# Two-layer latent and context block with delta-rule, attention and Fourier mixing

A Trainium2 kernel in Tile, and a series of changes to it. Each change is traced through the code, then its result is given.

The kernel runs two layers over two latent blocks of 512 columns and one context block of 256, projecting normalized activations with TensorE from weights split into a high and a low part. A gated delta-rule branch builds chunk matrices, inverts their 32 by 32 diagonal blocks in dn_solve and scans them in both directions, as generators that are advanced between pieces of projection, Fourier and attention work. Attention is a loop over tiles in layer: queries, scores and attend are staggered, and attend writes its share of the yt tiles, which are later split and used as matmul operands. Tiles come from tagged pools in SBUF, PSUM and DRAM, with fixed slot counts in SBUF and PSUM, and Tile derives the semaphores from the recorded accesses.

## The inputs

The reference program's inputs, by name, type and shape:

~~~text
x: float32 [1, 1024, 1024]
c: float32 [1, 1024]
ctx: float32 [1, 256, 1024]
c_ctx: float32 [1024]
norm1_g: float32 [2, 1024]
norm2_g: float32 [2, 1024]
w_ada: float32 [2, 1024, 6144]
b_ada: float32 [2, 6144]
w_in: float32 [2, 1024, 2320]
dn_conv_w: float32 [2, 3, 768]
dn_A_log: float32 [2, 2, 4]
dn_dt_bias: float32 [2, 2, 4]
dn_norm_g: float32 [2, 64]
ga_q_norm: float32 [2, 64]
ga_k_norm: float32 [2, 64]
wa_q_norm: float32 [2, 64]
wa_k_norm: float32 [2, 64]
wa_sink: float32 [2, 4]
w_out: float32 [2, 1024, 1024]
w_ffn_gate: float32 [2, 1024, 2816]
w_ffn_up: float32 [2, 1024, 2816]
w_ffn_down: float32 [2, 2816, 1024]
~~~

## The kernel

This version passes the check below. Parts that the changes do not touch are left out, as marked.

~~~python
import math
from contextlib import ExitStack
from itertools import chain
import numpy as np
import concourse.bass as bass
import concourse.tile as tile
from concourse import mybir
F32 = mybir.dt.float32
F32R = mybir.dt.float32r
BF16 = mybir.dt.bfloat16
AF = mybir.ActivationFunctionType
ALU = mybir.AluOpType
AX = mybir.AxisListType
PSUM = bass.MemoryType.PSUM
DRAM = bass.MemoryType.DRAM
D = 1024
SEQ = 1024
CTX = 256
L = 2
HID = 2816
NHID = HID // 128
EPS = 1e-6
NB = (512, 512, 256)
CT = 2
PN1, PN2, PBA, PCV, PDG, PDT, PAL, PSK, NPAR = 0, 8, 16, 64, 82, 83, 91, 99, 103
CID, CTF, CTR, CBK, CON, CTL, CRP, NCST = 0, 128, 256, 384, 512, 640, 768, 1536
BID, BDN, BWA, NBCST = 0, 128, 256, 640
TABLES = {AF.Silu: "silu_and_others", AF.Exp: "natural_log_exp_and_others", AF.Ln: "natural_log_exp_and_others"}
CFG = dict(u4=21, z4=4, o4=2, y4=3, u8=2, w=8, s2=6, k1=4)
class Kern:
    def __init__(self, ctx, tc, ins, out, dbg=None):
# ... lines 32 to 35 left out
        self.pool = ctx.enter_context(tc.tile_pool(name="sb", bufs=1))
        self.pp = ctx.enter_context(tc.tile_pool(name="ps", bufs=1, space=PSUM))
        self.dp = ctx.enter_context(tc.tile_pool(name="dr", bufs=1, space=DRAM))
# ... lines 39 to 42 left out
    def nm(self, s):
        self.n += 1
        return f"{s}_{self.n}"
    def one(self, shape, dt=F32, name="c"):
        n = self.nm(name)
        return self.pool.tile(shape, dt, name=n, tag=n, bufs=1)
    def t(self, tag, shape, dt=F32, bufs=None):
        return self.pool.tile(shape, dt, name=self.nm(tag), tag=tag, bufs=bufs or self.bufs.get(tag, 2))
    def u8(self, dt=F32, name="u8"):
        return self.t("u8", [128, 2048], dt)
    def s2(self, dt=F32):
        return self.t("s2", [128, 512], dt)
    def u4(self, dt=F32):
        return self.t("u4", [128, 1024], dt)
    def z4(self, dt=F32):
        return self.t("z4", [128, 1024], dt)
    def k1(self, dt=F32):
        return self.t("k1", [128, 256], dt)
    def w(self, dt=F32):
        return self.t("w", [128, 1088], dt)
    def dram(self, shape):
        n = self.nm("d")
        return self.dp.tile(shape, F32, name=n, tag=n)
    def ps(self):
        return self.pp.tile([128, 512], F32, name=self.nm("b1"), tag="b1", bufs=5)
    def d1(self):
        return self.pp.tile([128, 512], F32, name=self.nm("d1"), tag="d1", bufs=1)
    def d2(self):
        return self.pp.tile([128, 2, 512], F32, name=self.nm("d2"), tag="d2", bufs=1)
    def tap(self, name, ap):
        if name in self.dbg:
            a = ap.bitcast(F32) if ap.dtype == F32R else ap
            self.S.dma_start(out=self.dbg[name], in_=a)
    def act(self, out, in_, f, **kw):
        s = TABLES.get(f)
        if s is None:
            return self.A.activation(out, in_, f, **kw)
        if s != self.table:
            m = self.A.preload_act_table_set(s)
            for o in self.since:
                self.after(m, o)
            self.table, self.marker, self.since = s, m, []
        i = self.A.activation(out, in_, f, **kw)
        self.after(i, self.marker)
        self.since.append(i)
        return i
    def after(self, i, o):
        self.tc.add_manual_dep(i.ins, o.ins.name, mybir.DependencyInfo(
            mybir.DependencyClass.NoSync, mybir.DependencyReason.DATA), reason="table set")
    def inorder(self, group):
        if self.group:
            self.after(group[0], self.group[-1])
        self.group = group
    def tt(self, out, a, b, op, eng=None):
        return (eng or self.V).tensor_tensor(out=out, in0=a, in1=b, op=op)
    def stt(self, out, a, s, b, o0, o1):
        return self.V.scalar_tensor_tensor(out=out, in0=a, scalar=s, in1=b, op0=o0, op1=o1)
    def mm(self, out, l, r, start=True, stop=True):
        return self.T.matmul(out, l, r, start=start, stop=stop)
    def split(self, src, hi, lo, lo_eng=None):
        self.A.copy(hi, src)
        self.tt(lo, src, hi.bitcast(F32), ALU.subtract, lo_eng)
    def wload(self, src, n, lo_eng=None):
        raw, hi, lo = self.w(), self.w(F32R), self.w(F32R)
        self.last = self.S.dma_start(out=raw[:, :n], in_=src)
        self.split(raw[:, :n], hi[:, :n], lo[:, :n], lo_eng or self.G)
        return hi, lo
    def consts(self):
        i = self.ins
        self.cst = self.one([128, NCST])
        self.S.dma_start(out=self.cst, in_=i["cst"])
        self.bcst = self.one([128, NBCST], BF16)
        self.S.dma_start(out=self.bcst, in_=i["bcst"])
        c = self.cst
        self.ident = c[:, CID:CID + 128]
        self.tri = [c[:, CTF:CTF + 128], c[:, CTR:CTR + 128]]
        self.blk = c[:, CBK:CBK + 128]
        self.ones = c[:, CON:CON + 128]
        self.rope = c[:, CRP:CRP + 768].rearrange("p (t z i) -> p t z i", t=8, z=3)
        self.tri64 = c[:, CTL:CTL + 128].rearrange("p (d i) -> p d i", d=2)
        self.identb = self.bcst[:, BID:BID + 128]
        self.mdn = self.bcst[:, BDN:BDN + 128].rearrange("p (d i) -> p d i", d=2).unsqueeze(2).broadcast_to([128, 2, 4, 64])
        self.mwa = self.bcst[:, BWA:BWA + 384]
        self.identr, self.sel = self.one([128, 128], F32R), self.one([128, 128], F32R)
        self.A.copy(self.identr, self.ident)
        self.G.memset(self.sel.bitcast(F32), 0.0)
        self.G.memset(self.sel[0:12].bitcast(F32), 1.0)
        self.msk = self.one([64, 4])
        self.tt(self.msk, self.ident[0:64, 0:4], self.ident[0:64, 4:8], ALU.add)
        self.tt(self.msk, self.msk, self.ident[0:64, 8:12], ALU.add)
        self.nmr = [self.one([128, 64], F32R) for _ in range(3)]
        self.st = [self.one([128, 2, 2, 128]) for _ in range(2)]
        for z in [n.bitcast(F32) for n in self.nmr] + self.st:
            self.G.memset(z, 0.0)
        self.nn = 0
        self.par = []
        for l in range(L):
            p = self.one([128, NPAR])
            self.S.dma_start(out=p, in_=i["par"][l])
            self.par.append(p)
        cc = self.one([128, 16])
        self.S.dma_start(out=cc, in_=i["cc"])
        self.cs = self.one([128, 8, 32])
        self.V.memset(self.cs, 0.0)
        self.act(self.cs[:, :, 0:2], cc.rearrange("p (k r) -> p k r", r=2), AF.Silu)
        self.eps, self.ln8 = self.one([128, 1]), self.one([128, 1])
        self.V.memset(self.eps, EPS)
        self.V.memset(self.ln8, -math.log(8.0))
        self.nea = []
        for l in range(L):
            n = self.one([128, 8])
            self.act(n, self.par[l][:, PAL:PAL + 8], AF.Exp)
            self.V.tensor_scalar(out=n, in0=n, scalar1=-1.0, scalar2=None, op0=ALU.mult)
            self.nea.append(n)
        self.sk8, self.nsk8 = [], []
        for l in range(L):
            n = self.one([128, 4])
            self.V.tensor_scalar(out=n, in0=self.par[l][:, PSK:PSK + 4], scalar1=8.0, scalar2=None, op0=ALU.mult)
            self.sk8.append(n)
            n = self.one([128, 4])
            self.V.tensor_scalar(out=n, in0=self.sk8[-1], scalar1=-1.0, scalar2=None, op0=ALU.mult)
            self.nsk8.append(n)
        self.mod = [self.one([128, 2, 6, 8]) for _ in range(L)]
        self.am = [self.one([128, 2, 2, 8]) for _ in range(L)]
# ... lines 167 to 191 left out
    def act_tiles(self, blk, dt=F32, tags=None):
        n = NB[blk]
        per = 1024 // n
        ts = [self.t((tags or {}).get(j, "u4"), [128, 1024], dt).rearrange("p (k n) -> p k n", n=n) for j in range(8 // per)]
        return [ts[k // per][:, k % per, :] for k in range(8)], ts
    def xload(self, blk, src, after=None):
        x, ts = self.act_tiles(blk, tags=({0: "z4", 1: "z4", 2: "o4", 3: "o4"}, {}, {0: "z4", 1: "z4"})[blk])
        for j, t in enumerate(ts):
            s = src["ctxT"][j] if blk == CT else src["xT"][blk, j]
            d = self.S.dma_start(out=t, in_=s.rearrange("p (k n) -> p k n", n=NB[blk]))
            if after:
                self.after(d, after)
        return x
    def norm(self, x, blk, l, which, h):
# ... lines 206 to 228 left out
        for k in range(8):
# ... lines 230 to 233 left out
            yield
    def fm(self, ps, w, x, ks=range(8), first=True, last=True):
        wh, wl = w
        xh, xl = x
        ks = list(ks)
        out = []
        for j, k in enumerate(ks):
            a, b = first and j == 0, last and j == len(ks) - 1
            out.append(self.mm(ps, wh(k), xh(k), a, False))
            out.append(self.mm(ps, wh(k), xl(k), False, False))
            out.append(self.mm(ps, wl(k), xh(k), False, b))
        return out
    def wk(self, w, cols=128):
        return tuple((lambda k, v=t[:, :8 * cols].rearrange("p (k c) -> p k c", c=cols): v[:, k, :]) for t in w)
# ... lines 248 to 296 left out
    def proj_fm(self, l, m, blks, h, evict):
        w = self.wk(self.wload(self.ins["wdn"][l, m], 1024, self.V if CT in blks and m % 2 else self.G))
        for b in blks:
            ps = self.ps()[:, :NB[b]]
            self.fm(ps, w, (lambda k: h[b][0][k], lambda k: h[b][1][k]))
            evict(b, ps)
    def proj_tm(self, l, g, blks, h, evict, ab=(), bg=None):
        cols = 272 if g == 0 else 256
        src = self.ins["wt0"][l] if g == 0 else self.ins["wt"][l, g - 1]
        ws = [self.wload(src[kh], 4 * cols, self.V if CT in blks and kh else self.G) for kh in range(2)]
        ws = [[t[:, :4 * cols].rearrange("p (k c) -> p k c", c=cols) for t in w] for w in ws]
        for b in blks:
            n = 16 if b in ab else cols
            for j in range(NB[b] // 128):
                ps = self.ps()[:, :n]
                sl = slice(j * 128, (j + 1) * 128)
                for k in range(8):
                    wh, wl = ws[k // 4][0][:, k % 4, :n], ws[k // 4][1][:, k % 4, :n]
# ... lines 315 to 321 left out
    def dn_new(self, lat, l, with_o):
# ... lines 323 to 328 left out
            vt = {b: self.u4().rearrange("p (a n) -> p a n", a=2) for b in range(2)}
            s.kqb = lambda a, b: kq[a, b]
            s.vtb = lambda a, b: vt[b][:, a, :]
        else:
            kq = self.u4().rearrange("p (a j n) -> p a j n", a=2, j=2)
            vv = self.u4()
            vt = vv[:, :512].rearrange("p (a n) -> p a n", a=2)
            s.o4 = [vv[:, 512:].rearrange("p (t c) -> p t c", c=256)]
            S = self.u4().rearrange("p (d s i) -> p d s i", d=2, i=64)
            s.S = [S[:, d] for d in range(2)]
            s.kqb = lambda a, b: kq[:, a]
            s.vtb = lambda a, b: vt[:, a, :]
        s.kq = lambda a, t: s.kqb(a, t // 4 if lat else CT)[:, :, (t % 4) * 128:(t % 4 + 1) * 128]
        s.dr = [self.dram([128, 2, 768]) for _ in range(s.T)]
        s.edge = {}
        s.zd = self.dram([2, 4, 4 * s.T, 1024])
        return s
    def blocks(self):
        for d in range(2):
            for q in range(4):
                yield d, q, slice(32 * q, 32 * q + 32), slice(32 * (q % 2), 32 * (q % 2) + 32)
    def dn_conv(self, s, m, b, ps):
        n, a = NB[b], m % 2
        dst = s.vtb(a, b) if m < 2 else s.kqb(a, b)[:, 1 if m < 4 else 0, :]
        w = self.par[s.l][:, PCV + 3 * m:PCV + 3 * m + 3]
        self.act(dst, ps, AF.Copy, scale=w[:, 1:2])
        self.stt(dst[:, 1:n], ps[:, 0:n - 1], w[:, 0:1], dst[:, 1:n], ALU.mult, ALU.add)
        self.stt(dst[:, 0:n - 1], ps[:, 1:n], w[:, 2:3], dst[:, 0:n - 1], ALU.mult, ALU.add)
        if b == 0:
            e = self.t("edge", [128, 1], bufs=4)
            self.V.tensor_copy(e, ps[:, n - 1:n])
            s.edge[m] = (e, dst)
            return
        if b == 1:
            e, d0 = s.edge.pop(m)
            self.stt(dst[:, 0:1], e, w[:, 0:1], dst[:, 0:1], ALU.mult, ALU.add)
            self.stt(d0[:, 511:512], ps[:, 0:1], w[:, 2:3], d0[:, 511:512], ALU.mult, ALU.add)
            self.act(d0, d0, AF.Silu)
        self.act(dst, dst, AF.Silu)
    def dn_l2(self, s, a, j, b):
        n = NB[b]
        x = s.kqb(a, b)[:, j, :]
        z = self.z4()
        sq, rs = z[:, :n], z[:, 512:512 + n]
        self.tt(sq, x, x, ALU.mult, self.G)
# ... lines 374 to 378 left out
    def dn_gates(self, s):
        T, par = s.T, self.par[s.l]
        ab = s.ab[:, :T, :]
        sm = lambda tag: self.t(tag, [128, 8, 8])[:, :T, :]
        tmp = lambda: self.k1()[:, :T * 16].rearrange("p (t c) -> p t c", c=16)
        bc = lambda ap: ap.unsqueeze(1).broadcast_to([128, T, 8])
        u = tmp()
        self.tt(u[:, :, 0:8], ab[:, :, 0:8], bc(par[:, PDT:PDT + 8]), ALU.add)
        self.V.tensor_scalar(out=u[:, :, 8:16], in0=ab[:, :, 8:16], scalar1=-1.0, scalar2=None, op0=ALU.mult)
        e = tmp()
        self.act(e, u, AF.Abs)
        self.act(e, e, AF.Exp, scale=-1.0)
        self.act(e, e, AF.Ln, bias=1.0)
        self.stt(u, u, 0.0, e, ALU.max, ALU.add)
        G = sm("g_g")
# ... lines 394 to 400 left out
        def steps(x, d, c):
            x = x[:, :2 * T]
            return (x if d == 0 else x[:, ::-1])[:, c::2]
# ... lines 404 to 413 left out
        for c in range(2):
# ... lines 415 to 418 left out
            for e in range(2):
                r = slice(64 * e, 64 * e + 64)
                for d in range(2):
                    self.act(steps(s.GE[r, :, d, :], d, c), v[r, :, d, :, e], AF.Exp)
    def dn_decay(self, s, t):
        zt = self.z4()
        gt, dc = zt[:, :512], zt[:, 512:]
        g4 = gt.rearrange("p (d h i) -> p d h i", d=2, h=4)
        self.tt(g4, s.G[:, t, :].rearrange("p (d h) -> p d h", d=2).unsqueeze(3).broadcast_to([128, 2, 4, 64]),
                self.tri64.unsqueeze(2).broadcast_to([128, 2, 4, 64]), ALU.mult, self.G)
        ps = self.d1()
        self.mm(ps, self.blk, gt, True, False)
        self.mm(ps.rearrange("p (d h i) -> p d h i", d=2, h=4), self.identb, self.mdn, False, True)
        self.tt(dc.rearrange("p (c i) -> p c i", i=64), ps.rearrange("p (c i) -> p c i", i=64),
                s.BC[:, t, :].unsqueeze(2).broadcast_to([128, 8, 64]), ALU.add)
        self.act(dc, dc, AF.Exp)
        return dc
    def dn_gram(self, s, t, dc):
        b, o = (t // 4, t % 4) if s.lat else (CT, t)
        nj = 2 if s.with_o else 1
        gr = self.d2()
        for c in range(2):
            cs = slice(64 * c, 64 * c + 64)
            for a in range(2):
                for e in range(2):
                    er = slice(64 * e, 64 * e + 64)
                    kq = s.kq(a, t)
                    self.mm(gr[cs, e, a * 128:a * 128 + 64 * nj].rearrange("p (j i) -> p j i", i=64),
                            kq[er, 0, cs], kq[er, 0:nj, cs])
        for a in range(2):
            cs = slice(256 + a * 128, 384 + a * 128)
            self.T.transpose(gr[:, 0, cs], s.kq(a, t)[:, 0, :], self.ident)
            self.T.transpose(gr[:, 1, cs], s.vtb(a, b)[:, o * 128:(o + 1) * 128], self.ident)
        gv = gr[:, :, :256].rearrange("p e (a j i) -> p e a j i", a=2, j=2)
        dv = dc.rearrange("p (d a e i) -> p d e a i", d=2, a=2, e=2)
        ki = self.z4().rearrange("p (d c) -> p d c", d=2)
        v = self.k1()
        for d in range(2):
            sv = s.S[d][:, 4 * t:4 * t + 4, :].rearrange("p (a e) i -> p e a i", a=2)
            self.tt(sv, gv[:, :, :, 0], dv[:, d], ALU.mult)
            if s.with_o:
                self.tt(ki[:, d, 256:].rearrange("p (a e i) -> p e a i", a=2, e=2), gv[:, :, :, 1], dv[:, d], ALU.mult)
            self.tt(ki[:, d, :256].rearrange("p (h i) -> p h i", h=4), gr[:, 0, 256:].rearrange("p (h i) -> p h i", h=4),
                    s.KD[:, t, 4 * d:4 * d + 4].unsqueeze(2).broadcast_to([128, 4, 64]), ALU.mult)
        self.A.copy(v, gr[:, 1, 256:])
        n = 512 if s.with_o else 256
        self.S.dma_start(out=s.dr[t][:, :, 0:n], in_=ki[:, :, 0:n])
        self.S.dma_start(out=s.dr[t][:, :, 512:], in_=v.unsqueeze(1).broadcast_to([128, 2, 256]))
    def dn_solve(self, s):
        ns = 4 * s.T
        V = self.V
        zs = [self.z4() for _ in range(2)]
        for d in range(2):
            if ns == 32:
                self.S.dma_start(out=zs[d], in_=s.zd[d].rearrange("q s n -> (q s) n"))
            else:
                self.G.memset(zs[d], 0.0)
                for q in range(4):
                    self.S.dma_start(out=zs[d][32 * q:32 * q + ns], in_=s.zd[d, q])
        for j in range(1, 31):
            n = 31 - j
            for d in range(2):
                z, eng = zs[d].rearrange("p (r i) -> p r i", i=32), (V, self.G)[d]
                tmp = self.k1()[:, :n * j]
                if d == 0:
                    tmp = tmp.rearrange("p (r i) -> p r i", i=n)
                    at, u, v = z[:, 0:j, j + 1:32], z[:, 0:j, j:j + 1], z[:, j:j + 1, j + 1:32]
                else:
                    tmp = tmp.rearrange("p (r i) -> p r i", i=j)
                    at, u, v = z[:, j + 1:32, 0:j], z[:, j + 1:32, j:j + 1], z[:, j:j + 1, 0:j]
                self.tt(tmp, u.broadcast_to(list(tmp.shape)), v.broadcast_to(list(tmp.shape)), ALU.mult, eng)
                self.tt(at, at, tmp, ALU.subtract, eng)
            if j % 4 == 0:
                yield
        xt = self.z4().rearrange("p (s i) -> p s i", i=32)
        for d in range(2):
            (V, self.G)[d].memset(zs[d][:, ::33], -1.0)
            if ns == 32:
                self.S.dma_start(out=s.zd[d].rearrange("q s n -> (q s) n"), in_=zs[d])
            else:
                for q in range(4):
                    self.S.dma_start(out=s.zd[d, q], in_=zs[d][32 * q:32 * q + ns])
        for d, q, r, c in self.blocks():
            self.S.dma_start(out=s.S[d][r, :ns, c], in_=s.zd[d, q].rearrange("s (r i) -> r s i", i=32))
            if q % 2 == d:
                z = zs[d][r].rearrange("p (r i) -> p r i", i=32)
                V.transpose(out=xt[r].rearrange("p s i -> p i s"), in_=z)
        yield
        vt = self.z4().rearrange("p (s i) -> p s i", i=32)
        for s0 in range(0, ns, 16):
            n = min(16, ns - s0)
            pv = self.d1()[:, :n * 32].rearrange("p (s i) -> p s i", i=32)
            for i in range(n):
                for c in range(2):
                    for d in range(2):
                        k = slice(64 * c + 32 * d, 64 * c + 32 * d + 32)
                        o = slice(64 * c + 32 - 32 * d, 64 * c + 64 - 32 * d)
                        cb = slice(32 - 32 * d, 64 - 32 * d)
                        self.mm(pv[o, i, :], s.S[d][k, s0 + i, cb], xt[k, s0 + i, :])
            self.A.copy(vt[:, s0:s0 + n, :], pv)
            px = self.d1()[:, :n * 32].rearrange("p (s i) -> p s i", i=32)
            for i in range(n):
                for c in range(2):
                    for d in range(2):
                        k = slice(64 * c + 32 - 32 * d, 64 * c + 64 - 32 * d)
                        o = slice(64 * c + 32 * d, 64 * c + 32 * d + 32)
                        cb = slice(32 - 32 * d, 64 - 32 * d)
                        self.mm(px[o, i, :], vt[k, s0 + i, :], s.S[d][k, s0 + i, cb])
            for c in range(2):
                for d in range(2):
                    o = slice(64 * c + 32 * d, 64 * c + 32 * d + 32)
                    cb = slice(32 - 32 * d, 64 - 32 * d)
                    self.A.copy(s.S[d][o, s0:s0 + n, cb], px[o])
    def dn_scan(self, s):
        T, nj = s.T, 2 if s.with_o else 1
        if s.lat:
            s.o4 = [self.t("o4", [128, 1024]).rearrange("p (t c) -> p t c", c=256) for _ in range(2)]
        slot = lambda j: s.o4[j // 4][:, j % 4, :]
        half = [slice(0, 64), slice(64, 128)]
        for i in range(2 * T):
            ch = (i, 2 * T - 1 - i)
            Z = self.z4()
            kd, it, v, w = (Z[:, 256 * k:256 * k + 256] for k in range(4))
            for d in range(2):
                R = half[ch[d] % 2]
                src = s.dr[ch[d] // 2][R, d, :]
                if s.with_o:
                    self.S.dma_start(out=Z[R, :768], in_=src)
                else:
                    self.S.dma_start(out=kd[R], in_=src[:, :256])
                    self.S.dma_start(out=v[R], in_=src[:, 512:])
            cur, new = self.cur
            h4 = lambda ap: ap.rearrange("p (h v) -> p h v", h=4)
            if cur is not None:
                g = self.d2()
                for j in range(nj):
                    for a in range(2):
                        for d in range(2):
                            R, o = half[ch[d] % 2], 128 * a
                            self.mm(g[R, j, o:o + 128], s.kq(a, ch[d] // 2)[:, j, R], cur[:, d, a, :])
                eg = s.EG[:, i, :].unsqueeze(2).broadcast_to([128, 4, 64])
                for j in range(nj):
                    self.tt(h4(w), h4(g[:, j, :256]), eg, ALU.mult)
# ... lines 562 to 564 left out
            for h in range(4):
                hs = slice(64 * h, 64 * h + 64)
                for d in range(2):
                    R = half[ch[d] % 2]
# ... lines 569 to 589 left out
            if s.with_o:
                for h in range(4):
                    hs = slice(64 * h, 64 * h + 64)
                    for d in range(2):
                        R = half[ch[d] % 2]
# ... lines 595 to 605 left out
            yield
    def dn_out(self, s, zd, y):
        par, T, n = self.par[s.l], s.T, min(4, s.T)
        for G, o4 in enumerate(s.o4):
# ... lines 610 to 670 left out
    def q_evict(self, l, g):
        def f(b, j, ps):
            if g == 0:
                self.A.copy(self.ab[b][:, j, :], ps[:, 0:16])
                if ps.shape[1] == 16:
                    return
                ps = ps[:, 16:272]
            x = self.s2()
            self.qk_norm(l, ps, 4, 2 * g, None if b == CT else 4 * b + j, x[:, :256], x[:, 256:], x[:, 256:])
            self.S.dma_start(out=self.qd[l, g, b][:, j, :], in_=x[:, 256:])
        return f
    def kv_evict(self, l, g):
        def f(b, j, ps):
            x = self.s2()
            self.A.copy(x[:, 384:512], ps[:, 128:256])
            self.qk_norm(l, ps[:, 0:128], 2, 2 * g + 1, None if b == CT else 4 * b + j, x[:, :128], x[:, 128:256],
                         x[:, 256:384])
            self.S.dma_start(out=self.kvd[l, g, b][:, j, :], in_=x[:, 256:])
        return f
# ... lines 690 to 733 left out
    def queries(self, l, g, b, j):
        qr = self.s2().rearrange("p (h u i) -> p h u i", h=4, u=2)
        for u in range(2):
            self.S.dma_start(out=qr[:, :, u, :], in_=self.qd[l, g, b][:, j, :].rearrange("p (h i) -> p h i", h=4))
        ps = self.d1() if g else self.ps()
        for h in range(4):
            self.T.transpose(ps[:, h * 128:(h + 1) * 128], qr[:, h].rearrange("p u i -> p (u i)"), self.ident)
        qt = self.u4(F32R)
        q1, q2 = qt[:, :512], qt[:, 512:]
        self.A.copy(q1, ps)
        self.tt(q2[64:128], ps[64:128], q1[64:128].bitcast(F32), ALU.subtract)
        t = None if b == CT else 4 * b + j
        if t is None:
            loc = []
        else:
            loc = list(range(8)) if g == 0 else [i for i in (t - 1, t, t + 1) if 0 <= i < 8]
        return q1, q2, loc, t
    def scores(self, l, g, K, q1, q2, loc, t):
        mx = self.t("mx", [128, 4, 4])
        for h in range(4):
            kv, q = h // 2, q1[:, h * 128:(h + 1) * 128]
            if g == 0:
                runs = [CT] if t is None else [CT, 0, 1]
                for n, i in enumerate(runs):
                    ps = self.ps()[:, :NB[i]]
                    self.mm(ps, q, K[i][0][:, kv])
                    self.V.tensor_reduce(out=mx[:, h, n:n + 1], in_=ps, axis=AX.X, op=ALU.max)
                    yield
            else:
                if h % 2:
                    continue
                runs, n = [0, 1] if loc else [0], 128 * len(loc)
                two = self.d1().rearrange("p (e n) -> p e n", e=2)
                for e in range(2):
                    self.mm(two[:, e], q1[:, (h + e) * 128:(h + e + 1) * 128], K[CT][0][:, kv])
                self.V.tensor_reduce(out=mx[:, h:h + 2, 0], in_=two, axis=AX.X, op=ALU.max)
                if loc:
                    two = self.d2()
                    m = 128 * (1 + loc[0] - t)
                    for e in range(2):
                        q = q1[:, (h + e) * 128:(h + e + 1) * 128]
                        self.mm(two[:, e, :n], self.identb, self.mwa[:, m:m + n], True, False)
                        for c in range(2):
                            p = [i for i in loc if i // 4 == c]
                            if p:
                                o, k = 128 * (p[0] - loc[0]), 128 * (p[0] % 4)
                                self.mm(two[:, e, o:o + 128 * len(p)], q, K[c][0][:, kv, k:k + 128 * len(p)], False,
                                        p[-1] == loc[-1])
                    self.V.tensor_reduce(out=mx[:, h:h + 2, 1], in_=two[:, :, :n], axis=AX.X, op=ALU.max)
                yield
        nm = self.nmr[self.nn % 3]
        self.nn += 1
        m1 = mx[:, :, 0]
        if len(runs) == 2:
            self.tt(m1, m1, mx[:, :, 1], ALU.max)
        elif len(runs) == 3:
            m1 = self.t("m1", [128, 4])
            self.V.tensor_reduce(out=m1, in_=mx[:, :, :3], axis=AX.X, op=ALU.max)
        if g == 1:
            self.stt(nm[:, 0:4], m1, -1.0, self.nsk8[l], ALU.mult, ALU.min)
        else:
            self.V.tensor_scalar(out=nm[:, 0:4], in0=m1, scalar1=-1.0, scalar2=None, op0=ALU.mult)
        ps = (self.d1() if g else self.ps())[0:64, :128]
        self.mm(ps, nm, self.identr)
        self.tt(q2[0:64].rearrange("p (h n) -> p h n", h=4), ps.unsqueeze(1).broadcast_to([64, 4, 128]),
                self.msk.unsqueeze(2).broadcast_to([64, 4, 128]), ALU.mult)
        yield
    def attend(self, l, g, b, j, K, sc, y):
        q1, q2, loc, t = sc
        keys = [(CT, 0), (CT, 1)] + [(i // 4, i % 4) for i in loc]
        py2, first = self.ps(), None
        for i in range(0, len(keys), 2):
            for kv in range(2):
                qs = slice(256 * kv, 256 * kv + 256)
                py = py2[:, qs]
                kk = keys[i:i + 2]
                w = 256 * len(kk)
                ps = self.ps()
                for a, (kb, kt) in enumerate(kk):
                    o, ks = ps[:, 256 * a:256 * a + 256], slice(128 * kt, 128 * kt + 128)
                    msk = g == 1 and kb != CT and 4 * kb + kt != t
                    self.mm(o, K[kb][0][:, kv, ks], q1[:, qs], True, False)
                    self.mm(o, K[kb][1][:, kv, ks], q2[:, qs], False, not msk)
                    if msk:
                        m = 256 if 4 * kb + kt < t else 0
                        self.mm(o.rearrange("p (h n) -> p h n", h=2), self.identb,
                                self.mwa[:, m:m + 128].unsqueeze(1).broadcast_to([128, 2, 128]), False, True)
                P, hl = self.s2(), (self.w if g else self.u4)(F32R)
                hi, lo = hl[:, :w], hl[:, 512:512 + w]
                odd = (i // 2 + kv) % 2
                if g == 0 or odd:
                    self.act(hi, ps[:, :w], AF.Exp, scale=0.125)
                self.act(P[:, :w], ps[:, :w], AF.Exp, scale=0.125)
                if g and not odd:
                    self.V.tensor_copy(hi, P[:, :w])
                self.tt(lo, P[:, :w], hi.bitcast(F32), ALU.subtract, self.G if g or odd else self.V)
                for a, (kb, kt) in enumerate(kk):
                    v = K[kb][2][kt][:, kv]
                    cs = slice(256 * a, 256 * a + 256)
                    e = kv == 1 and i + a == len(keys) - 1
                    m = self.mm(py, v[:, 0:128], hi[:, cs], first is None, False)
                    if first is None:
                        first = m
                    elif i + a == 0:
                        self.after(m, first)
                    self.mm(py[0:64], v[:, 128:192], hi[:, cs], False, False)
                    m = self.mm(py, v[:, 0:128], lo[:, cs], False, e)
                if g == 1 and i == 0 and kv == 1:
                    fin, sp = self.t("o4", [128, 1024]), self.d1()
                    num, sk = fin[:, :512], fin[:, 512:]
                    self.mm(sp, self.sel, q2)
                    self.act(sk[64:128], sp[64:128], AF.Exp, scale=0.125)
                yield
        if g == 0:
            num, sk = self.s2(), self.s2()
        r = sk
        self.A.copy(num, py2)
        if g == 1:
            self.tt(num[64:128], num[64:128], sk[64:128], ALU.add)
        self.act(r[0:64], num[64:128], AF.Ln)
        self.act(r[0:64], r[0:64], AF.Exp, scale=-1.0)
        for kv in range(2):
            o = slice(j * 128, j * 128 + 128)
            for e in range(2):
                c = slice(256 * kv + 128 * e, 256 * kv + 128 * e + 128)
                self.tt(y(1 + g, kv, b)[64 * e:64 * e + 64, o], num[0:64, c], r[0:64, c], ALU.mult)
            yield
    def u_evict(self, l):
        def f(b, j, ps):
            u = self.s2()[:, :256]
            self.A.copy(u, ps)
            self.S.dma_start(out=self.ud[l, b][:, j, :], in_=u)
        return f
    def u_load(self, l, b):
        n = NB[b] // 128
        raw, hi, lo = (x[:, :256 * n].rearrange("p (t c) -> p t c", c=256)
                       for x in (self.u4(), self.u4(F32R), self.u4(F32R)))
        self.S.dma_start(out=raw, in_=self.ud[l, b])
        self.split(raw, hi, lo, self.G)
        return hi, lo
    def chan(self, ps, z, uh, ul, first, last):
        th, tl = self.chn[0][:, z, :], self.chn[1][:, z, :]
        self.mm(ps, th, uh, first, False)
        self.mm(ps, th, ul, False, False)
        self.mm(ps, tl, uh, False, last)
    def fourier(self, l, y):
# ... lines 880 to 882 left out
        for z in range(2):
            pz = [self.ps() for _ in range(2)]
            for k2 in range(4):
                hi, lo = (t[:, :1024].rearrange("p (t n) -> p t n", t=2) for t in
                          self.wload(self.ins["tabl"][z, k2], 1024, self.V if k2 % 2 else self.G))
                for kk in range(2):
                    t = 2 * k2 + kk
                    for c in range(2):
                        self.mm(pz[c], uh(0, t, c), hi[:, kk, :], t == 0, False)
                        self.mm(pz[c], uh(0, t, c), lo[:, kk, :], False, False)
                        self.mm(pz[c], uh(1, t, c), hi[:, kk, :], False, t == 7)
                yield
            for c in range(2):
                m = self.u4(F32R)
                self.split(pz[c], m[:, :512], m[:, 512:], self.V)
                mid.append(m)
        for c in range(2):
            mc, ms = mid[c], mid[2 + c]
# ... lines 901 to 938 left out
    def layer(self, l, H, pre=iter(()), side=iter(())):
# ... lines 940 to 945 left out
        def z_evict(m):
            def f(b, ps):
                z = self.s2()[:, :NB[b]]
                self.act(z, ps, AF.Silu)
                self.S.dma_start(out=zd[m - 6, b], in_=z)
            return f
# ... lines 952 to 957 left out
        def y(g, kt, b):
            if b == CT:
                if (g // 2, CT) not in yt:
                    yt[g // 2, CT] = self.t("u4" if g > 1 else "y4", [128, 1024]).rearrange("p (g k n) -> p g k n", g=2, k=2)
                return yt[g // 2, CT][:, g % 2, kt, :]
            if (g, b) not in yt:
                yt[g, b] = self.t("u4" if g else "y4", [128, 1024]).rearrange("p (k n) -> p k n", k=2)
            return yt[g, b][:, kt, :]
# ... lines 966 to 969 left out
        for m in range(8):
            if wc or m not in (2, 3, 6, 7):
                self.proj_fm(l, m, (CT,), H, z_evict(m) if m > 5 else lambda b, ps: self.dn_conv(sc, m, b, ps))
                next(pre, None)
                next(pre, None)
        for g, ev in tm:
            if wc or g in (0, 1, 3):
                self.proj_tm(l, g, (CT,), H, ev, () if wc else (0,), bg=lambda: [next(pre, None) for _ in range(2)])
        for _ in pre:
# ... lines 979 to 996 left out
        K = [{}, {}]
        dn = chain(l2, self.dn_prep(sl, False), both(self.dn_solve(sl), self.dn_scan(sc)), self.dn_scan(sl), self.dn_out(sc, zd, y) if wc else (),
                   self.dn_out(sl, zd, y))
        step = lambda: next(dn, None)
        for g, ev in tm[1:]:
            self.proj_tm(l, g, (0, 1), H, ev, bg=step)
        ch = self.s2()[:, :256]
        self.S.dma_start(out=ch, in_=i["chan"])
        ct = self.s2(F32R).rearrange("p (u z c) -> p u z c", u=2, z=2)
        self.chn = [ct[:, u] for u in range(2)]
        self.split(ch.rearrange("p (z c) -> p z c", z=2), self.chn[0], self.chn[1], self.V)
        if wc:
            self.fourier_ctx(y)
        for _ in self.fourier(l, y):
            step()
        for _ in self.kv_load(l, 0, K[0]):
            step()
        tiles = [(g, b, j) for g in range(2) for b in ((CT, 0, 1) if wc else (0, 1)) for j in range(NB[b] // 128)]
        nt = len(tiles) // 2
        queue = [self.queries(l, *tiles[0])]
        for n in range(len(tiles) + 1):
            if n == nt:
                for c in range(2):
                    hi = self.nmr[0][:, 4:8]
                    for nm in self.nmr:
                        if c == 0:
                            self.A.copy(nm[:, 4:8], self.sk8[l])
                        else:
                            self.tt(nm[:, 8:12], self.sk8[l], hi.bitcast(F32), ALU.subtract)
            if n == nt - 1:
                for _ in dn:
                    pass
                for _ in self.kv_load(l, 1, K[1]):
                    pass
            gens = []
            if n < len(tiles) - 1:
                queue.append(self.queries(l, *tiles[n + 1]))
            if n < len(tiles):
                gens.append(self.scores(l, tiles[n][0], K[tiles[n][0]], *queue[n]))
            if n > 0:
                g, b, j = tiles[n - 1]
                gens.append(self.attend(l, g, b, j, K[g], queue[n - 1], y))
            c = 0
            while gens:
                gens = [x for x in gens if next(x, self) is not self]
                c += 1
                if c % 3 == 0:
                    step()
        blks = (CT, 0, 1) if wc else (0, 1)
        xn = {b: self.xload(b, self.xsrc[l]) for b in blks}
        gate = self.mod[l][:, :, 2, :]
        h2 = {}
        before = iter(())
        for b in blks:
            yh, yl = {}, {}
            for g in (1, 2, 3, 0):
                if b != CT or g in (2, 0):
                    f = yt[g // 2 if b == CT else g, b]
                    if g in (1, 3) or b == CT:
                        low = self.u8(F32R)
                    hi, lo = (t.rearrange(*(("p (g k n) -> p g k n",) if b == CT else ("p (k n) -> p k n",)), k=2, n=NB[b])
                              for t in (self.u4(F32R), low[:, 1024:] if g in (2, 0) else low[:, :1024]))
                    self.split(f, hi, lo, self.V if g in (1, 2) else self.G)
                    for e in ((g // 2 * 2, g // 2 * 2 + 1) if b == CT else (g,)):
                        for k in range(2):
                            yh[2 * e + k], yl[2 * e + k] = ((t[:, e % 2, k] if b == CT else t[:, k]) for t in (hi, lo))
            norm = self.norm(xn[b], b, l, 1, h2)
            for m in range(8):
# ... lines 1065 to 1091 left out
    def dn_l2s(self, s):
        for b in s.blks:
            for a in range(2):
                for j in range(2 if s.with_o else 1):
                    self.dn_l2(s, a, j, b)
                    yield
    def dn_prep(self, s, l2=True):
        if l2:
            yield from self.dn_l2s(s)
        if s.lat:
            s.S = [self.u8().rearrange("p (s i) -> p s i", i=64) for _ in range(2)]
        self.dn_gates(s)
        yield
        dc = self.dn_decay(s, 0)
        for t in range(s.T):
            nxt = self.dn_decay(s, t + 1) if t + 1 < s.T else None
            self.dn_gram(s, t, dc)
            dc = nxt
            if t % 4 == 3 or t + 1 == s.T:
                a = slice(t // 4 * 16, 4 * t + 4)
                for d, q, r, c in self.blocks():
                    self.S.dma_start(out=s.zd[d, q, a].rearrange("s (r i) -> r s i", i=32), in_=s.S[d][r, a, c])
            yield
    def run(self):
        self.consts()
        self.qd, self.kvd, self.ud = {}, {}, {}
        x = {CT: self.xload(CT, self.ins)}
        for md in (1, 0):
            for _ in self.ada(0, md):
                pass
        xs = {"xT": self.dp.tile([2, 4, 128, 1024], F32, name="xs", tag="xs")}
        self.xsrc = [self.ins, xs]
        H = {}
        for _ in self.norm(x[CT], CT, 0, 0, H):
            pass
        def rest():
            for b in (0, 1):
                yield from self.norm(self.xload(b, self.ins, self.last), b, 0, 0, H)
        H = self.layer(0, H, rest(),
                       chain(*(self.ada(0, md) for md in range(2, 6))))
        self.layer(1, H)
def both(*gens):
    gens = list(gens)
    while gens:
        for g in list(gens):
            try:
                yield next(g)
            except StopIteration:
                gens.remove(g)
class Seq:
    pass
# ... lines 1143 to 1167 left out
    def table(m):
        t, k = np.arange(m)[:, None], np.arange(m // 2)[None, :]
        a = 2 * np.pi * ((t * k) % m) / m
        c, s = np.cos(a), np.sin(a)
        s[:, 0] = (-1.0) ** np.arange(m)
        return c, s
# ... lines 1174 to 1192 left out
    def fm(w, n):
        return w.reshape(L, 8, 128, n, 128).transpose(0, 3, 2, 1, 4).reshape(L, n, 128, 1024)
    def tm(w):
        c = w.shape[-1]
        return w.reshape(L, 2, 4, 128, c).transpose(0, 1, 3, 2, 4).reshape(L, 2, 128, 4 * c)
# ... lines 1198 to 1215 left out
def kernel(**inputs):
# ... lines 1217 to 1220 left out
    aps = {k: nc.dram_tensor(k, v.shape, mybir.dt.from_np(v.dtype), kind="ExternalInput").ap() for k, v in a.items()}
    out = nc.dram_tensor("yT", (2, 4, 128, 1024), F32, kind="ExternalOutput").ap()
# ... lines 1223 to 1229 left out
~~~

## The check

Each version is built for the chip and then run in the instruction-level simulator with its race detector on. The run must end, and the outputs must be finite and agree with the reference within bounds. A version can fail by a data race (a PSUM bank conflict among them), a semaphore race, a deadlock, NaN or inf, wrong values, a read of memory that it has not written, or a refusal by the build. The simulator fills memory that was never written with NaN and refuses most reads of bytes that still belong to an earlier tile. Tile gives a tile its slot at its first write; tiles of one tag take their slots in the order in which the code first writes them, while other ready work may be reordered; a deadlock over slots is found when the kernel is built.

## Change 1, to the kernel above

This one passes the check and is taken as given; some later changes start from it.

~~~diff
--- before.py
+++ after.py
@@ -801,11 +801,11 @@
     def attend(self, l, g, b, j, K, sc, y):
         q1, q2, loc, t = sc
         keys = [(CT, 0), (CT, 1)] + [(i // 4, i % 4) for i in loc]
-        py2, first = self.ps(), None
+        PY = [self.ps()[:, :256] for _ in range(2)]
         for i in range(0, len(keys), 2):
             for kv in range(2):
                 qs = slice(256 * kv, 256 * kv + 256)
-                py = py2[:, qs]
+                py = PY[kv]
                 kk = keys[i:i + 2]
                 w = 256 * len(kk)
                 ps = self.ps()
@@ -830,14 +830,10 @@
                 for a, (kb, kt) in enumerate(kk):
                     v = K[kb][2][kt][:, kv]
                     cs = slice(256 * a, 256 * a + 256)
-                    e = kv == 1 and i + a == len(keys) - 1
-                    m = self.mm(py, v[:, 0:128], hi[:, cs], first is None, False)
-                    if first is None:
-                        first = m
-                    elif i + a == 0:
-                        self.after(m, first)
+                    f, e = i + a == 0, i + a == len(keys) - 1
+                    self.mm(py, v[:, 0:128], hi[:, cs], f, False)
                     self.mm(py[0:64], v[:, 128:192], hi[:, cs], False, False)
-                    m = self.mm(py, v[:, 0:128], lo[:, cs], False, e)
+                    self.mm(py, v[:, 0:128], lo[:, cs], False, e)
                 if g == 1 and i == 0 and kv == 1:
                     fin, sp = self.t("o4", [128, 1024]), self.d1()
                     num, sk = fin[:, :512], fin[:, 512:]
@@ -847,7 +843,9 @@
         if g == 0:
             num, sk = self.s2(), self.s2()
         r = sk
-        self.A.copy(num, py2)
+        for kv in range(2):
+            qs = slice(256 * kv, 256 * kv + 256)
+            self.A.copy(num[:, qs], PY[kv])
         if g == 1:
             self.tt(num[64:128], num[64:128], sk[64:128], ALU.add)
         self.act(r[0:64], num[64:128], AF.Ln)
@@ -1014,7 +1012,7 @@
         tiles = [(g, b, j) for g in range(2) for b in ((CT, 0, 1) if wc else (0, 1)) for j in range(NB[b] // 128)]
         nt = len(tiles) // 2
         queue = [self.queries(l, *tiles[0])]
-        for n in range(len(tiles) + 1):
+        for n in range(len(tiles) + 2):
             if n == nt:
                 for c in range(2):
                     hi = self.nmr[0][:, 4:8]
@@ -1033,9 +1031,9 @@
                 queue.append(self.queries(l, *tiles[n + 1]))
             if n < len(tiles):
                 gens.append(self.scores(l, tiles[n][0], K[tiles[n][0]], *queue[n]))
-            if n > 0:
-                g, b, j = tiles[n - 1]
-                gens.append(self.attend(l, g, b, j, K[g], queue[n - 1], y))
+            if n > 1:
+                g, b, j = tiles[n - 2]
+                gens.append(self.attend(l, g, b, j, K[g], queue[n - 2], y))
             c = 0
             while gens:
                 gens = [x for x in gens if next(x, self) is not self]
~~~

## Change 2, on top of change 1

~~~diff
--- before.py
+++ after.py
@@ -1012,7 +1012,7 @@
         tiles = [(g, b, j) for g in range(2) for b in ((CT, 0, 1) if wc else (0, 1)) for j in range(NB[b] // 128)]
         nt = len(tiles) // 2
         queue = [self.queries(l, *tiles[0])]
-        for n in range(len(tiles) + 2):
+        for n in range(len(tiles) + 1):
             if n == nt:
                 for c in range(2):
                     hi = self.nmr[0][:, 4:8]
~~~

The change shortens the tile loop in layer from len(tiles) + 2 iterations to len(tiles) + 1, with attend still taking tiles[n - 2]. Two things are to be checked: whether the iterations at nt - 1 and nt keep their order against the g == 0 attends, and whether every entry of tiles reaches attend so that all of yt is written before split reads it.

`tiles` lists every g == 0 entry first, and `nt` is their count. The last of them is scored at n = nt - 1, before `if n == nt:` rewrites columns 4 to 11 of nmr. Apart from that rewrite itself, only scores reads nmr in the printed loop; attend reads the q2 that scores has completed. The load at nt - 1 fills K[1], while a g == 0 attend takes K[0], so the attends at nt and nt + 1 keep their operands. This place holds.

With the context block there are 2 + 4 + 4 = 10 entries per g, 20 in all. `range(len(tiles) + 1)` ends at n = 20, where `tiles[n - 2]` is entry 18. Entry 19, (1, 1, 3), gets queries and scores but no attend. It alone would write columns 384 to 511 of both halves of yt[2, 1], through `y(1 + g, kv, b)`.

After the loop, at b = 1 and g = 2, `f` is yt[2, 1], and `self.A.copy(hi, src)` inside split reads all of it. The tile sits in a reused u4 slot, so the unwritten columns still belong to an earlier u4 tile.

Verdict: it reads memory that it has not written, or goes out of bounds.

Result: the version read memory that it had not written, or went out of bounds.

~~~text
RuntimeError: Attempt to read data for sbuf tensor u4_1726_9364 (id: 1143) accessed memory that's potentially conflicting with
  - u4_1529_8453 (line 50, 
~~~

## Change 3, to the kernel above

~~~diff
--- before.py
+++ after.py
@@ -1033,9 +1033,9 @@
                 queue.append(self.queries(l, *tiles[n + 1]))
             if n < len(tiles):
                 gens.append(self.scores(l, tiles[n][0], K[tiles[n][0]], *queue[n]))
-            if n > 0:
-                g, b, j = tiles[n - 1]
-                gens.append(self.attend(l, g, b, j, K[g], queue[n - 1], y))
+            if n > 1:
+                g, b, j = tiles[n - 2]
+                gens.append(self.attend(l, g, b, j, K[g], queue[n - 2], y))
             c = 0
             while gens:
                 gens = [x for x in gens if next(x, self) is not self]
@@ -1107,10 +1107,6 @@
             nxt = self.dn_decay(s, t + 1) if t + 1 < s.T else None
             self.dn_gram(s, t, dc)
             dc = nxt
-            if t % 4 == 3 or t + 1 == s.T:
-                a = slice(t // 4 * 16, 4 * t + 4)
-                for d, q, r, c in self.blocks():
-                    self.S.dma_start(out=s.zd[d, q, a].rearrange("s (r i) -> r s i", i=32), in_=s.S[d][r, a, c])
             yield
     def run(self):
         self.consts()
~~~

The change makes attend take tiles[n - 2] from n > 1 onward with the loop bound kept, and removes from dn_prep the DMAs from s.S into s.zd. Two things are to be checked: whether s.zd is written before dn_solve loads zs from it, and whether every entry of tiles reaches attend so that yt is complete when it is split.

dn_gram writes its products into s.S, and the removed DMAs carried the 32 by 32 diagonal blocks from there into s.zd. What remains is in dn_solve: the load of zs, the elimination, a store of zs into s.zd and a load into s.S. The first access to s.zd is therefore a read of a DRAM tile that nothing has filled, which is NaN. For the context, T = 2 and ns = 8: the `memset(zs[d], 0.0)` comes first, and the source of each DMA of `s.zd[d, q]` is then 8 rows of NaN. The context's scan is paired with `self.dn_solve(sl)`, so its own solve is the earlier one, and the break is at that load.

The loop ends at n = len(tiles), so the last attend takes index len(tiles) - 2. Entry (1, 1, 3) is skipped, and yt[2, 1] lacks columns 384 to 511 when split reads it. This second fault is met later: split follows the g == 1 attends, whose `fin` tiles of tag o4 are first written after the latent scan's o4 tiles.

Verdict: it produces NaN or inf.

Result: the version produced NaN or inf.

~~~text
NonfiniteError: d_101_330 has 8192 nan elements, 100%
~~~

## Change 4, to the kernel above

~~~diff
--- before.py
+++ after.py
@@ -1033,9 +1033,9 @@
                 queue.append(self.queries(l, *tiles[n + 1]))
             if n < len(tiles):
                 gens.append(self.scores(l, tiles[n][0], K[tiles[n][0]], *queue[n]))
-            if n > 0:
-                g, b, j = tiles[n - 1]
-                gens.append(self.attend(l, g, b, j, K[g], queue[n - 1], y))
+            if n > 1:
+                g, b, j = tiles[n - 2]
+                gens.append(self.attend(l, g, b, j, K[g], queue[n - 2], y))
             c = 0
             while gens:
                 gens = [x for x in gens if next(x, self) is not self]
~~~

The change makes attend run from n > 1 on tiles[n - 2] rather than from n > 0 on tiles[n - 1], with the loop over len(tiles) + 1 unchanged. Two things are to be checked: whether every entry of tiles reaches attend so that yt is fully written, and whether the u4 slots hold the q1 and q2 tiles of queries for one more iteration.

`tiles` ends with (1, 1, 3), since g, b and j are nested in that order. The loop is `range(len(tiles) + 1)`, so n stops at len(tiles), and `tiles[n - 2]` stops at index len(tiles) - 2. With the context that is entry 18 of 0 to 19. The last entry passes through queries and scores, but no attend is ever created for it.

Only that attend writes columns 384 to 511 of yt[2, 1], for kv 0 and 1, in `self.tt(y(1 + g, kv, b)[64 * e:64 * e + 64, o], ...)`. The entries with j = 0 to 2 cover columns 0 to 383. After the loop `f = yt[g // 2 if b == CT else g, b]` reaches yt[2, 1], and `self.split(f, hi, lo, ...)` reads both halves in full. Its u4 slot was used before, so the gap holds bytes of an earlier u4 tile.

For the query tiles, iteration n now keeps those of n - 2, n - 1, n and n + 1. Tile frees a slot only after the last access, so each attend that runs still reads its own q1 and q2. The fault is in the skipped entry.

Verdict: it reads memory that it has not written, or goes out of bounds.

Result: the version read memory that it had not written, or went out of bounds.

~~~text
RuntimeError: Attempt to read data for sbuf tensor u4_1709_9330 (id: 1143) accessed memory that's potentially conflicting with
  - u4_1519_8434 (line 50, 
~~~

## Change 5, on top of change 1

~~~diff
--- before.py
+++ after.py
@@ -341,12 +341,7 @@
         s.kq = lambda a, t: s.kqb(a, t // 4 if lat else CT)[:, :, (t % 4) * 128:(t % 4 + 1) * 128]
         s.dr = [self.dram([128, 2, 768]) for _ in range(s.T)]
         s.edge = {}
-        s.zd = self.dram([2, 4, 4 * s.T, 1024])
         return s
-    def blocks(self):
-        for d in range(2):
-            for q in range(4):
-                yield d, q, slice(32 * q, 32 * q + 32), slice(32 * (q % 2), 32 * (q % 2) + 32)
     def dn_conv(self, s, m, b, ps):
         n, a = NB[b], m % 2
         dst = s.vtb(a, b) if m < 2 else s.kqb(a, b)[:, 1 if m < 4 else 0, :]
@@ -467,43 +462,46 @@
     def dn_solve(self, s):
         ns = 4 * s.T
         V = self.V
-        zs = [self.z4() for _ in range(2)]
+        zs = []
+        xt = self.z4().rearrange("p (s i) -> p s i", i=32)
         for d in range(2):
-            if ns == 32:
-                self.S.dma_start(out=zs[d], in_=s.zd[d].rearrange("q s n -> (q s) n"))
-            else:
-                self.G.memset(zs[d], 0.0)
-                for q in range(4):
-                    self.S.dma_start(out=zs[d][32 * q:32 * q + ns], in_=s.zd[d, q])
+            z = self.z4().rearrange("p (a b) -> p a b", a=32)
+            for q in range(4):
+                r = slice(32 * q, 32 * q + 32)
+                cb = slice(32 * (q % 2), 32 * (q % 2) + 32)
+                src = s.S[d][r, :ns, cb]
+                if ns < 32:
+                    src = src.unsqueeze(1).broadcast_to([32, 32 // ns, ns, 32]).rearrange("p r s i -> p i r s")
+                else:
+                    src = src.rearrange("p s i -> p i s")
+                V.transpose(out=z[r] if d == 0 else z[r].rearrange("p a b -> p b a"), in_=src)
+            zs.append(z)
         for j in range(1, 31):
             n = 31 - j
             for d in range(2):
-                z, eng = zs[d].rearrange("p (r i) -> p r i", i=32), (V, self.G)[d]
-                tmp = self.k1()[:, :n * j]
-                if d == 0:
-                    tmp = tmp.rearrange("p (r i) -> p r i", i=n)
-                    at, u, v = z[:, 0:j, j + 1:32], z[:, 0:j, j:j + 1], z[:, j:j + 1, j + 1:32]
-                else:
-                    tmp = tmp.rearrange("p (r i) -> p r i", i=j)
-                    at, u, v = z[:, j + 1:32, 0:j], z[:, j + 1:32, j:j + 1], z[:, j:j + 1, 0:j]
-                self.tt(tmp, u.broadcast_to(list(tmp.shape)), v.broadcast_to(list(tmp.shape)), ALU.mult, eng)
-                self.tt(at, at, tmp, ALU.subtract, eng)
+                z, eng = zs[d], (V, self.G)[d]
+                tmp = self.k1()[:, :n * j].rearrange("p (i c) -> p i c", c=j)
+                self.tt(tmp, z[:, j + 1:32, j:j + 1].broadcast_to([128, n, j]),
+                        z[:, j:j + 1, 0:j].broadcast_to([128, n, j]), ALU.mult, eng)
+                self.tt(z[:, j + 1:32, 0:j], z[:, j + 1:32, 0:j], tmp, ALU.subtract, eng)
             if j % 4 == 0:
                 yield
-        xt = self.z4().rearrange("p (s i) -> p s i", i=32)
         for d in range(2):
-            (V, self.G)[d].memset(zs[d][:, ::33], -1.0)
-            if ns == 32:
-                self.S.dma_start(out=s.zd[d].rearrange("q s n -> (q s) n"), in_=zs[d])
-            else:
-                for q in range(4):
-                    self.S.dma_start(out=s.zd[d, q], in_=zs[d][32 * q:32 * q + ns])
-        for d, q, r, c in self.blocks():
-            self.S.dma_start(out=s.S[d][r, :ns, c], in_=s.zd[d, q].rearrange("s (r i) -> r s i", i=32))
-            if q % 2 == d:
-                z = zs[d][r].rearrange("p (r i) -> p r i", i=32)
-                V.transpose(out=xt[r].rearrange("p s i -> p i s"), in_=z)
-        yield
+            (V, self.G)[d].memset(zs[d].rearrange("p a b -> p (a b)")[:, ::33], -1.0)
+        for d in range(2):
+            z = zs[d]
+            tmp = self.z4().rearrange("p (s i) -> p s i", i=32) if ns < 32 else None
+            for q in range(4):
+                r = slice(32 * q, 32 * q + 32)
+                cb = slice(32 * (q % 2), 32 * (q % 2) + 32)
+                nat, rev = z[r], z[r].rearrange("p a b -> p b a")
+                if ns == 32:
+                    V.transpose(out=s.S[d][r, :, cb].rearrange("p s i -> p i s"), in_=nat if d == 0 else rev)
+                else:
+                    V.transpose(out=tmp[r].rearrange("p s i -> p i s"), in_=nat if d == 0 else rev)
+                    self.A.copy(s.S[d][r, :, cb], tmp[r, :ns, :])
+                if q % 2 == d:
+                    V.transpose(out=xt[r].rearrange("p s i -> p i s"), in_=rev if d == 0 else nat)
         vt = self.z4().rearrange("p (s i) -> p s i", i=32)
         for s0 in range(0, ns, 16):
             n = min(16, ns - s0)
@@ -1105,10 +1103,6 @@
             nxt = self.dn_decay(s, t + 1) if t + 1 < s.T else None
             self.dn_gram(s, t, dc)
             dc = nxt
-            if t % 4 == 3 or t + 1 == s.T:
-                a = slice(t // 4 * 16, 4 * t + 4)
-                for d, q, r, c in self.blocks():
-                    self.S.dma_start(out=s.zd[d, q, a].rearrange("s (r i) -> r s i", i=32), in_=s.S[d][r, a, c])
             yield
     def run(self):
         self.consts()
~~~

The change drops s.zd and its DMAs, has dn_solve move blocks between s.S and zs with VectorE transposes, and uses one lower-triangular elimination for both directions. Two things are to be checked: whether the nat and rev views give s.S and xt the right orientation for each d and ns, and whether the four z4 slots cover xt, zs, tmp and vt beside the interleaved dn_scan.

The VectorE transpose swaps partition and inner index within 32 by 32 blocks, so the view [row, column, s] of s.S becomes [s, column, row]. For d == 0, `z` then has a = column and b = row; for d == 1 the swapped output view gives a = row and b = column. The update of `z[:, j + 1:32, 0:j]` is the earlier upper update transposed for d == 0, and the earlier lower one for d == 1. Going back, nat for d == 0 and rev for d == 1 both present [s, column, row], so s.S receives [row, s, column]. xt takes the opposite view and receives [column, s, row], as its matmuls expect. With ns = 8 the broadcast fills all 32 lanes, and `tmp[r, :ns, :]` keeps eight.

Slots of z4 are given at first write. dn_solve yields only inside the j loop, holding the two zs, so each dn_scan step has two slots for Z, the one z4 tile in its printed lines. Afterwards, for ns = 8, zs, the first tmp and xt make four; the d == 0 pass frees zs[0] and that tmp before the second tmp. For ns = 32, zs, xt and vt are four.

Verdict: it passes the check.

Result: the version passed the check.
